# A change to a kernel

A Trainium2 kernel in raw Bass. Each change is traced through the code before it is run; then its result is given, and at the end why.

## The inputs

From the reference program:

~~~python
D_MODEL = 1024
BATCH = 1
SEQ = 512
DEPTH = 2
N_HEADS_A = 4
DIFF_QK_DIM = 64
DIFF_V_DIM = 128
N_HEADS_B = 4
SB_DIM = 64
N_GROUPS_C = 4
SGU_DIM = 64
CHUNK = 128
QBLOCK = 128
WIDTH_A = N_HEADS_A * DIFF_V_DIM
WIDTH_B = N_HEADS_B * SB_DIM
WIDTH_C = N_GROUPS_C * SGU_DIM
D_MIX = WIDTH_A + WIDTH_B + WIDTH_C
IN_WIDTHS = (N_HEADS_A * 2 * DIFF_QK_DIM, N_HEADS_A * 2 * DIFF_QK_DIM, WIDTH_A,
             WIDTH_B, WIDTH_B, WIDTH_B, WIDTH_C, WIDTH_C)
D_IN = 2816
ROPE_THETA = 500000.0
ROPE_DIM = DIFF_QK_DIM // 4
MAX_POS_OFFSET = 1024
MEM_LEN = 256
CROSS_HEADS = 4
CROSS_DIM = 64
CROSS_WIDTH = CROSS_HEADS * CROSS_DIM
N_EXPERT_GROUPS = 4
EXPERTS_PER_GROUP = 4
N_EXPERTS = N_EXPERT_GROUPS * EXPERTS_PER_GROUP
TOP_K_IN_GROUP = 2
D_EXPERT = 512
EPS = 1e-6
kernel_name = "hybrid_diff_stickbreak_sgu_hmoe"
~~~

The reference program's inputs, by name, type and shape:

~~~text
x: float32 [1, 512, 1024]
mem: float32 [1, 256, 1024]
positions: int32 [1, 512]
norm_mix: float32 [2, 1024]
w_in: float32 [2, 1024, 2816]
lam_q1: float32 [2, 64]
lam_k1: float32 [2, 64]
lam_q2: float32 [2, 64]
lam_k2: float32 [2, 64]
subln_a: float32 [2, 128]
norm_b_out: float32 [2, 256]
sgu_norm: float32 [2, 256]
w_spatial: float32 [2, 4, 128, 128]
b_spatial: float32 [2, 4, 128]
norm_c_out: float32 [2, 256]
w_out: float32 [2, 1024, 1024]
norm_cross: float32 [2, 1024]
norm_mem: float32 [2, 1024]
w_cq: float32 [2, 1024, 256]
w_ck: float32 [2, 1024, 256]
w_cv: float32 [2, 1024, 256]
w_co: float32 [2, 256, 1024]
norm_ffn: float32 [2, 1024]
w_group: float32 [2, 1024, 4]
b_group: float32 [2, 4]
w_router: float32 [2, 1024, 16]
b_router: float32 [2, 16]
w_gate: float32 [2, 16, 1024, 512]
w_up: float32 [2, 16, 1024, 512]
w_down: float32 [2, 16, 512, 1024]
norm_final: float32 [1024]
~~~

## The kernel

This version passes the check below. Parts that the changes do not touch are left out, as marked.

~~~python
import math
from contextlib import ExitStack
import numpy as np
import concourse.bass as bass
from concourse import mybir
F32, F32R, BF16, I32 = mybir.dt.float32, mybir.dt.float32r, mybir.dt.bfloat16, mybir.dt.int32
ALU, ACT, AX = mybir.AluOpType, mybir.ActivationFunctionType, mybir.AxisListType
P = 128
D, S, DEPTH, M = 1024, 512, 2, 256
T, C, MT = S // P, D // P, M // P
H = 4
E, G, F = 16, 4, 512
# ... lines 13 to 19 left out
W_IN, W_OUT, W_CQ, W_CO, W_NEXT = 0, 6, 8, 9, 10
def first_piece(l):
    return 2 + l * (12 + 3 * E)
def memory_piece(l):
# ... lines 24 to 29 stand in the diff
    if p < 2:
        return (4, 5)[p]
    l = 0 if p < first_piece(1) else 1
    if p >= expert_piece(l):
        return (p - expert_piece(l) + 4) % SLOTS
    return (p - first_piece(l)) % 4
# ... lines 36 to 42 left out
class Signal:
    def __init__(self, sem, per_layer=0, unit=1):
        self.sem, self.per_layer, self.unit, self.count = sem, per_layer, unit, 0
    def __call__(self, l, k):
        return self.sem, (k + l * self.per_layer) * self.unit
def done(engine, ins, sig):
    ins.then_inc(sig.sem, 1)
    sig.count += 1
    engine.wait_ge(sig.sem, sig.count)
def trunk(nc, x, mem, positions, norm_mix, w_in, lam_q1, lam_k1, lam_q2, lam_k2, subln_a,
# ... lines 53 to 56 left out
    with ctx:
# ... lines 58 to 61 left out
        with nc.sbuf_tensor("ring_r", [P, SLOTS, PW], F32R) as ring_r:
            pass
        ring = sb("ring", [P, SLOTS, PW])
        X = sb("X", [P, T, D])
        with nc.sbuf_tensor("hT_r", [P, 2, C, S], F32R) as hT_r:
            pass
        hT = sb("hT", [P, C, S])
        work = sb("work", [P, 11264])
        xn = sb("xn", [P, T, D])
        kmT = sb("kmT", [P, 2, M])
        vm = sb("vm", [P, MT, 256])
        wsT = sb("wsT", [P, G, P])
        rows = sb("rows", [P, 1172])
        gains = sb("gains", [P, DEPTH, 4, C])
        wr = sb("wr", [P, C, G + E])
        bsp = sb("bsp", [P, G])
        ident = sb("ident", [P, P])
# ... lines 79 to 82 left out
        keep = sb("keep", [P, P])
# ... lines 84 to 99 left out
        gate = sb("gate", [P, 2, T])
# ... lines 101 to 105 left out
        bank = [ctx.enter_context(nc.psum_tensor(f"bank{i}", [P, 512], F32)) for i in range(8)]
# ... lines 107 to 110 left out
        def cut(buf, start, *shape):
            n = int(np.prod(shape))
            v = buf[:, start:start + n]
            if len(shape) == 2:
                return v.rearrange("p (a b) -> p a b", a=shape[0])
            if len(shape) == 3:
                return v.rearrange("p (a b c) -> p a b c", a=shape[0], b=shape[1])
            return v
        aT = cut(work, 0, 8, S)
# ... lines 120 to 126 stand in the diff
        mraw = cut(work, 9216, MT, D)
        mn = cut(work, 4096, MT, D)
        pa0 = [cut(work, 9216, 512), cut(work, 10240, 512), rt[:, 0:512]]
        pa1 = [cut(work, 9728, 512), cut(work, 10752, 512)]
        h_flat = hT[:, :, :].rearrange("p c s -> p (c s)")
        sp_buf = h_flat[:, 0:1280]
# ... lines 133 to 139 stand in the diff
        oc = cut(work, 5120, 2, 256)
        ocT = cut(work, 5632, 2, S)
        xg = cut(work, 0, 2, D)
        xgT = cut(work, 2048, 2, D)
        sg = cut(work, 4096, 2, F)
# ... lines 145 to 152 stand in the diff
        def piece(p):
            return ring[:, slot(p), :]
        def piece_half(p, half, n):
            return piece(p)[:, half * 4 * n:(half + 1) * 4 * n].rearrange("p (c n) -> p c n", n=n)
        def split_half(half, n):
            buf = ring_r[:, SPLIT_SLOTS[half], :]
            return [buf[:, a:a + 4 * n].rearrange("p (c n) -> p c n", n=n) for a in (0, PW // 2)]
        def stat(i, n=1):
            return st[:, i:i + n]
        R_LOG, R_EG, R_E2, R_OG, R_PG, R_EL, R_TMP, R_O1, R_O2, R_GI, R_I, R_PR, R_W = (
            0, 80, 96, 104, 120, 128, 144, 208, 224, 240, 244, 252, 316)
        SS, SEED, TMP = 0, 16, 32
# ... lines 165 to 167 left out
        LAM = 192
        def signal(name, per_layer=0, unit=1):
            return Signal(sem(name), per_layer, unit)
        consts_made, eps_made, mh_done = signal("consts_made"), signal("eps_made"), signal("mh_done")
        wr_loaded = [signal(f"wr_loaded_{l}", unit=16) for l in range(DEPTH)]
        x_loaded, mem_loaded, pos_loaded = signal("x_loaded", unit=16), signal("mem_loaded", unit=16), signal("pos_loaded", unit=16)
        list_cleared = [signal(f"list_cleared_{l}", unit=16) for l in range(DEPTH)]
        list_filled = [signal(f"list_filled_{l}", unit=16) for l in range(DEPTH)]
        piece_loaded = [signal(f"piece_loaded_{i}", 0, 16) for i in range(SLOTS)]
        act_step, dve_step = signal("act_step"), signal("dve_step")
        angles, rope = signal("angles"), signal("rope")
        mem_seed, mem_norm, mem_tp = signal("mem_seed"), signal("mem_norm"), signal("mem_tp")
        mh_stored, mh_loaded = signal("mh_stored", 0, 16), signal("mh_loaded", 1, 16)
        rows_loaded = [signal(f"rows_loaded_{l}", unit=16) for l in range(DEPTH + 1)]
        gains_loaded = signal("gains_loaded", 4, 16)
# ... lines 183 to 189 stand in the diff
        proj, proj_act, proj_dve = signal("proj", 24), signal("proj_act", 20), signal("proj_dve", 8)
        rotated, a_tr, aT_act, aT_dve = signal("rotated", T), signal("a_tr", 8), signal("aT_act", 4), signal("aT_dve", 4)
        ws_tr, ws_ready, c_mm, c_out = signal("ws_tr", 1), signal("ws_ready", 1), signal("c_mm", 2), signal("c_out", 2)
        g_sq, g_ss, g_seed, g_out = (signal(n, 7) for n in ("g_sq", "g_ss", "g_seed", "g_out"))
        lam_sum, lam_exp, lam_ready = signal("lam_sum", 1), signal("lam_exp", 1), signal("lam_ready", 1)
# ... lines 195 to 213 left out
        over_w = [signal(f"over_w_{l}", unit=16) for l in range(DEPTH)]
        over_ids_in = [signal(f"over_ids_in_{l}", unit=16) for l in range(DEPTH)]
        over_go = [signal(f"over_go_{l}") for l in range(DEPTH)]
        over_x = [signal(f"over_x_{l}", unit=16) for l in range(DEPTH)]
        over_y = [signal(f"over_y_{l}", unit=16) for l in range(DEPTH)]
# ... lines 219 to 225 stand in the diff
        block = ctx.enter_context(nc.Block())
        def load_rows(eng, l):
            for n, v in enumerate((lam_q1, lam_q2, lam_k1, lam_k2)):
                a = ROWS["lam"][0] + 64 * n
                eng.dma_start(rows[:, a:a + 64], v[l].partition_broadcast(P)).then_inc(rows_loaded[l].sem, 16)
            for name, v in (("subln", subln_a), ("b_out", norm_b_out), ("sgu", sgu_norm), ("c_out", norm_c_out)):
                a, n = ROWS[name]
                eng.dma_start(rows[:, a:a + n], v[l].partition_broadcast(P)).then_inc(rows_loaded[l].sem, 16)
            a = ROWS["route"][0]
            eng.dma_start(rows[:, a:a + G], b_group[l].partition_broadcast(P)).then_inc(rows_loaded[l].sem, 16)
            eng.dma_start(rows[:, a + G:a + G + E], b_router[l].partition_broadcast(P)).then_inc(rows_loaded[l].sem, 16)
            eng.dma_start(bsp[:, :], b_spatial[l].rearrange("g t -> t g"),
                          allow_slow_non_contiguous=True).then_inc(rows_loaded[l].sem, 16)
            eng.dma_start(wr[:, :, 0:G], w_group[l].rearrange("(p c) g -> p c g", c=C)).then_inc(wr_loaded[l].sem, 16)
# ... lines 240 to 246 stand in the diff
            elif q == 15:
                eng.wait_ge(*o_mm(l, 4))
            elif q >= 3:
                eng.wait_ge(*proj(l, 2 * (q - 1)))
        @block.sync
        def _(sp):
            released = [None] * PIECES
            for l in range(DEPTH):
                m, f, x_ = memory_piece(l), first_piece(l), expert_piece(l)
# ... lines 256 to 261 left out
            def load(p, dst, src, wait=True):
                if TURN[p] and wait:
                    sp.wait_ge(*released[max(q for q in range(p) if slot(q) == slot(p))])
                sp.dma_start(dst, src).then_inc(piece_loaded[slot(p)].sem, 16)
            def wide(p, n):
                return piece(p)[:, 0:C * n].rearrange("p (c n) -> p c n", n=n)
            def columns(w, a, n):
                return w[:, a:a + n].rearrange("(p c) n -> p c n", c=C)
            def memory_weights(l):
                for n, w in enumerate((w_ck, w_cv)):
                    p = memory_piece(l) + n
                    load(p, wide(p, 256), columns(w[l], 0, 256))
            for t in range(T):
                sp.dma_start(X[:, t, :], x[0, t * P:(t + 1) * P, :]).then_inc(x_loaded.sem, 16)
            for l in range(DEPTH):
# ... lines 277 to 284 stand in the diff
                load(f + W_CO, piece(f + W_CO)[:, 0:2 * D], w_co[l].rearrange("(p c) n -> p (c n)", c=2))
                if l + 1 < DEPTH:
                    memory_weights(l + 1)
                sp.wait_ge(*o_mm(l, 8))
# ... lines 289 to 297 left out
                def expert_in_loop(k, a):
                    i, p = 2 * k + a, b + 3 * a - 1
                    sp.wait_ge(*gate_done(l, i - 1))
                    load(p, piece(p), gate_v[i], False)
                    sp.wait_ge(*gate_up(l, i - 1))
                    load(p + 1, piece(p + 1), up_v[i], False)
                    sp.wait_ge(*down(l, 2 * i - 4))
# ... lines 305 to 313 left out
                sp.wait_ge(*pos_ready(l, 1))
                more = sp.value_load(over[0:1, 0:1], min_val=0, max_val=1)
                with sp.If(more > 0):
                    sp.wait_ge(*down(l, 2 * E))
                    with sp.Fori(0, E) as e:
                        with sp.Fori(0, 3) as r:
                            sp.wait_ge(over_pe[l].sem, e * 15 + r * 5 + 1)
                            for n, w in enumerate((gate_v, up_v, down_v)):
                                sp.dma_start(ring[:, n, :], w[e]).then_inc(over_w[l].sem, 16)
                    sp.wait_ge(*over_w[l](0, 3 * OVER))
                    sp.wait_ge(*over_pe[l](0, 5 * OVER + 1))
                sp.end_ifs()
        @block.gpsimd
        def _(pool):
# ... lines 328 to 352 left out
                                 allow_small_or_imprecise_dtypes=True))
            const(nc.gpsimd.memset(zero_i[:, :], 0))
            def combine(l, y):
# ... lines 356 to 366 stand in the diff
                    pool.wait_ge(*ranks(l - 1, 1))
                    pool.wait_ge(*pos_ready(l - 1, 1))
                    load_rows(pool, l)
                else:
                    pool.wait_ge(*mh_done(0, 4))
                    pool.dma_start(mh_dram[:, :], mhT[:, :, :].rearrange("p c m -> p (c m)")).then_inc(mh_stored.sem, 16)
                    pool.wait_ge(*mh_stored(0, 1))
                if l + 1 < DEPTH:
# ... lines 375 to 377 left out
                pool.dma_start(xn_dram[:, :].rearrange("(t p) d -> p t d", p=P), xn[:, :, :]).then_inc(xn_stored.sem, 16)
# ... lines 379 to 416 left out
            pool.wait_ge(*lists_ready(DEPTH - 1, 1))
            pool.dma_start(rows[:, 0:D], norm_final.partition_broadcast(P)).then_inc(rows_loaded[DEPTH].sem, 16)
        @block.scalar
        def _(act):
            def step(ins):
                done(act, ins, act_step)
            def rstd_seed(n, width, sig, at=0):
                step(nc.scalar.activation(stat(SEED + at, n), stat(SS + at, n), ACT.Ln, bias=eps_col[:, :], scale=1.0 / width))
                done(act, nc.scalar.activation(stat(SEED + at, n), stat(SEED + at, n), ACT.Exp, scale=-0.5), sig)
# ... lines 426 to 445 stand in the diff
            for n, g in enumerate((norm_mix, norm_cross, norm_ffn, norm_mem)):
                act.dma_start(gains[:, :, n, :], g.rearrange("l (p c) -> p l c", c=C)).then_inc(gains_loaded.sem, 16)
            nc.scalar.preload_act_table_set("natural_log_exp_and_others")
            act.wait_ge(*mem_loaded(0, 1))
            for t in range(MT):
                step(nc.scalar.activation(mn[:, t, :], mraw[:, t, :], ACT.Square, accum_out=stat(SS + 8 + t)))
            act.wait_ge(*eps_made(0, 1))
            rstd_seed(MT, D, mem_seed, 8)
            act.wait_ge(*x_loaded(0, T))
            for t in range(T):
                norm_tile("mix", t)
# ... lines 457 to 461 left out
            def split_high(l, q):
                p, half, n = split_piece(l, q)
                act.wait_ge(piece_loaded[slot(p)].sem, 16 * (TURN[p] + 1))
                wait_split_free(act, l, q)
                done(act, nc.scalar.activation(split_half(half, n)[0], piece_half(p, half, n), ACT.Copy), w_hi)
            act.wait_ge(*gains_loaded(0, 4))
            for l in range(DEPTH):
                if l == 0:
                    memory_keys(0)
                    act.wait_ge(*kv(0, 4))
                    split_high(0, 0)
                    split_high(0, 1)
# ... lines 474 to 521 stand in the diff
                        act.wait_ge(*a_max(l, i + 1))
                        if i >= 3:
                            act.wait_ge(*a_tp(l, i - 2))
                        for m in range(2):
                            o = pa1[i % 2] if m else pa0[i % 3]
                            done(act, nc.scalar.activation(o[:, 0:n], bank[(2 * i + m) % 3][:, 0:n], ACT.Exp,
                                                           bias=stat(MAXA + 2 * i + m), scale=0.125,
                                                           accum_out=stat(SUMA + 2 * i + m)), a_exp)
# ... lines 530 to 536 left out
                def a_norm(i):
# ... lines 538 to 541 left out
                    if i >= 8 and (i - 8) % H == 0 and (i - 8) // H < T:
                        act.wait_ge(*g_ss(l, 3 + (i - 8) // H))
# ... lines 544 to 616 left out
                def moe_step(k, a, gu=True, dn=True):
                    i = 2 * k + a
                    if dn:
                        act.wait_ge(*act_tp(l, i))
                        nc.scalar.activation(actT[:, (a - 1) % 2, :], bank[7][:, :], ACT.Copy).then_inc(actT_out.sem, 1)
# ... lines 622 to 626 left out
                    if dn:
# ... lines 628 to 630 left out
                        for n in range(2):
                            act.wait_ge(*down(l, 2 * i - 1 + n))
                            nc.scalar.activation(yo[:, s, 512 * n:512 * n + 512], bank[4 + n][:, :], ACT.Copy).then_inc(y_out.sem, 1)
# ... lines 634 to 644 left out
                with act.If(more > 0):
                    act.wait_ge(*y_stored[0](l, E // 2))
                    with act.Fori(0, E) as e:
                        with act.Fori(0, 3) as r:
# ... lines 649 to 653 left out
                            nc.scalar.activation(actT[:, 0, :], bank[7][:, :], ACT.Copy).then_inc(oa, 1)
                            act.wait_ge(over_pe[l].sem, 5 * n + 1 + 5)
                            for q in range(2):
                                nc.scalar.activation(yo[:, 0, 512 * q:512 * q + 512], bank[4 + q][:, :], ACT.Copy).then_inc(oa, 1)
# ... lines 658 to 661 left out
            act.wait_ge(*xn_stored(DEPTH - 1, 1))
            nc.scalar.preload_act_table_set("natural_log_exp_and_others")
            for t in range(T):
                act.wait_ge(*x_moe(DEPTH - 1, 2 * t + 2))
                norm_tile("mix", t)
            for t in range(T):
                act.wait_ge(*out_ready(0, t + 1))
                act.dma_start(out[0, t * P:(t + 1) * P, :], X[:, t, :]).then_inc(out_stored.sem, 16)
            act.wait_ge(*out_stored(0, T))
        @block.vector
        def _(dve):
            def step(ins):
                done(dve, ins, dve_step)
            def scale_(o, i, s1, s2=None, op0=ALU.mult, op1=ALU.add):
                return nc.vector.tensor_scalar(o, i, s1, s2, op0, *([] if s2 is None else [op1]))
            def tt(o, a, b, op=ALU.mult):
                return nc.vector.tensor_tensor(o, a, b, op)
            def newton(n, width, at=0):
                r, t_ = stat(SEED + at, n), stat(TMP + at, n)
                step(scale_(t_, stat(SS + at, n), 1.0 / width, EPS))
                step(tt(t_, t_, r))
                step(tt(t_, t_, r))
                step(scale_(t_, t_, -0.5, 1.5))
                step(tt(r, r, t_))
            def norm_tile(l, name, t):
# ... lines 687 to 700 stand in the diff
                    if c < C - 1:
                        ins.then_inc(dve_step.sem, 1)
                        dve_step.count += 1
                done(dve, ins, norm_dve["mix"])
            def split_low(l, q):
                p, half, n = split_piece(l, q)
                hi, lo = split_half(half, n)
                dve.wait_ge(*w_hi(l, q + 1))
                wait_split_free(dve, l, q)
                done(dve, tt(lo, piece_half(p, half, n), hi.bitcast(F32), ALU.subtract), w_lo)
            def norm_evac_tile(l, name, g, t, b):
                dve.wait_ge(*norm_tp[name](l, 2 * t + 1))
                done(dve, tt(hT[:, 0:4, t * P:(t + 1) * P], bank[b][:, :].rearrange("p (c s) -> p c s", c=4),
                             gains[:, l, g, 0:4][:, :, None].broadcast_to([P, 4, P])), norm_dve[name])
            def group_sums(l, k, tmp, n):
                dve.wait_ge(*g_sq(l, k + 1))
                done(dve, nc.vector.tensor_reduce(stat(SS, n), tmp, AX.X, ALU.add), g_ss)
            def group_scale(l, k, view, n, width, outer, gain, inner, factor=1.0):
                dve.wait_ge(*g_seed(l, k + 1))
                newton(n, width)
                r = stat(SEED, n)
                if outer:
                    r = r.rearrange("p (t g) -> p t g", t=outer)[:, :, :, None].broadcast_to([P, outer, n // outer, width])
                    step(tt(view, view, r))
                    done(dve, tt(inner, inner, gain[:, None, :].broadcast_to([P, outer, inner.shape[2]])), g_out)
                else:
                    step(tt(view, view, r[:, :, None].broadcast_to([P, n, width])))
                    done(dve, nc.vector.scalar_tensor_tensor(view, view, factor, gain[:, None, :].broadcast_to([P, n, width]),
                                                             ALU.mult, ALU.mult), g_out)
            def row(name):
                a, n = ROWS[name]
                return rows[:, a:a + n]
# ... lines 733 to 763 left out
            def memory_gain(l, src):
                done(dve, tt(mg[:, :, :], src[:, :, :], gains[:, l, 3, :][:, :, None].broadcast_to([P, C, M])), mg_ready)
# ... lines 766 to 769 left out
            dve.wait_ge(*gains_loaded(0, 4))
            memory_gain(0, mhT)
            for t in range(T):
# ... lines 773 to 803 stand in the diff
                    si = cs[:, 1, t, :][:, None, :].broadcast_to([P, 16, HALF])
                    q = [cut(rot[:, n, :], 0, 16, HALF) for n in range(4)]
                    step(tt(q[0], lo, co))
                    step(tt(q[1], hi, si))
                    step(tt(q[2], hi, co))
# ... lines 809 to 845 stand in the diff
                        dve.wait_ge(*a_scores(l, i + 1))
                        for m in range(2):
                            step(nc.vector.reduce_max(stat(MAXA + 2 * i + m), bank[(2 * i + m) % 3][:, 0:n], AX.X))
                        done(dve, scale_(stat(MAXA + 2 * i, 2), stat(MAXA + 2 * i, 2), -0.125), a_max)
# ... lines 850 to 1035 left out
                def moe_step(k, a, gu=True, xt=True):
                    i = 2 * k + a
                    if xt:
                        for half in range(2):
                            dve.wait_ge(*xg_tp(l, 2 * (i + 1) + half + 1))
                            evac_rows(half, (a + 1) % 2).then_inc(xg_out.sem, 1)
# ... lines 1042 to 1056 left out
                with dve.If(more > 0):
                    with dve.Fori(0, E) as e:
                        with dve.Fori(0, 3) as r:
                            n, od = 3 * e + r, over_dve[l].sem
                            for half in range(2):
                                dve.wait_ge(over_pe[l].sem, 5 * n + 1 + half + 1)
                                evac_rows(half, 0).then_inc(od, 1)
# ... lines 1064 to 1079 stand in the diff
                return nc.tensor.matmul(o, w, v, start=first, stop=last)
            def use(p, k=0):
                pe.wait_ge(piece_loaded[slot(p)].sem, 16 * (TURN[p] + 1 + k))
            def wide(p, n):
                return piece(p)[:, 0:C * n].rearrange("p (c n) -> p c n", n=n)
            def norm_tile(l, name, t, banks):
                pe.wait_ge(*norm_xn[name](l, t + 1))
                for half in range(2):
                    for c in range(4):
                        ins = nc.tensor.transpose(bank[banks[half]][:, c * P:(c + 1) * P], xn[:, t, 4 * half + c::C], ident[:, :])
                    ins.then_inc(norm_tp[name].sem, 1)
            def normed(l, name):
                pe.wait_ge(*norm_act[name](l, T))
                pe.wait_ge(*norm_dve[name](l, T))
# ... lines 1094 to 1120 left out
            for j in range(4):
                for c in (2 * j, 2 * j + 1):
                    for t in range(MT):
                        ins = nc.tensor.transpose(bank[j][:, (c % 2) * M + t * P:(c % 2) * M + (t + 1) * P], mn[:, t, c::C], ident[:, :])
                ins.then_inc(mem_tp.sem, 1)
            pe.wait_ge(*mh_done(0, 4))
            memory_keys(0)
            memory_values(0)
            pe.wait_ge(*k_out(0, 2))
# ... lines 1130 to 1181 stand in the diff
                    if i < U:
                        t, h = i // H, i % H
                        n = P * (t + 1)
# ... lines 1185 to 1244 left out
                pe.wait_ge(*lam_ready(l, 1))
# ... lines 1246 to 1248 left out
                pe.wait_ge(*g_out(l, 7))
# ... lines 1250 to 1253 left out
                for g in range(2):
                    for half in range(2):
                        if g == 0:
                            pe.wait_ge(*mixT_lo(l, 4 * half + 4))
                        pe.wait_ge(*w_lo(l, 12 + 2 * g + half + 1))
# ... lines 1259 to 1285 left out
                for i in range(T + 4):
# ... lines 1287 to 1328 left out
                    if 0 <= t < T:
                        if t >= 2:
                            pe.wait_ge(*norm_act["ffn"](l, t - 1))
                            pe.wait_ge(*norm_dve["ffn"](l, t - 1))
# ... lines 1333 to 1366 left out
                def moe_step(k, a, gu=True, xt=True, dn=True):
# ... lines 1368 to 1370 left out
                    if gu:
# ... lines 1372 to 1375 left out
                        product(bank[bk][:, :], xgT[:, s, :], wide(p, 512), C).then_inc(gate_done.sem, 1)
# ... lines 1377 to 1388 left out
                    if gu:
                        use(p + 1, k)
                        product(bank[bk + 1][:, :], xgT[:, s, :], wide(p + 1, 512), C).then_inc(gate_up.sem, 1)
# ... lines 1392 to 1456 left out
~~~

## The check

Each version is built for the chip and then run in the instruction-level simulator with its race detector on. The run must end, and the outputs must be finite and agree with the reference within bounds. A version can fail by a data race, a semaphore race, a deadlock, NaN or inf, wrong values, a read of memory that it has not written, or a refusal by the build. The simulator fills memory that was never written with NaN and refuses most reads of bytes that still belong to an earlier tile. The race detector takes semaphore waits and drains, with what follows from them, as order. Queue order serves between TensorE's matmuls and transposes, except in the row-tile case below; on another engine it does not order a compute instruction's write after an earlier compute instruction's read, whatever the distance. It also counts as data races, when nothing orders them, two engines on one PSUM bank and 32-partition quadrant, reads included; two matmuls from different row tiles of one tiling mode into one bank and quadrant; and two Pool instructions in which different Q7 cores both read or both write the same 16 partitions, the cores being counted from each operand's start partition. A wait on an engine's compute instruction covers its earlier compute instructions. Most reads of SBUF or PSUM bytes last written under another tensor's name are refused, padding included.

## Change 1, to the kernel above

~~~diff
--- before.py
+++ after.py
@@ -24,6 +24,7 @@
     return first_piece(l - 1) + W_NEXT if l else 0
 def expert_piece(l):
     return first_piece(l) + (12 if l + 1 < DEPTH else 10)
+ORDER = (4, 5, 0, 1, 2, 3)
 PIECES = expert_piece(DEPTH - 1) + 3 * E
 SPLIT_SLOTS = (4, 5)
 def slot(p):
@@ -120,7 +121,8 @@
         bT = cut(work, 4096, 4, S)
         av = cut(work, 6144, T, 512)
         bv = cut(work, 8192, T, 256)
-        rot = cut(work, 9216, 4, 128)
+        rot = cut(work, 4096, 4, 128)
+        sq_c = cut(work, 4608, 1024)
         cuv = cut(work, 9216, T, 512)
         mhT = cut(work, 0, C, M)
         mg = cut(work, 9216, C, M)
@@ -133,7 +135,6 @@
         w_buf = h_flat[:, 1280:2560]
         pT = cut(h_flat, 2560, 2, 512)
         sq = h_flat[:, 3584:4096]
-        sq_big = h_flat[:, 0:1024]
         cqT = cut(work, 0, 2, S)
         pc = cut(work, 1024, 2, H, M)
         pcT = cut(work, 3072, 2, 1024)
@@ -145,8 +146,7 @@
         act_ = cut(work, 5120, 2, F)
         actT = cut(work, 6144, 2, F)
         yo = cut(work, 7168, 2, D)
-        sq_moe = cut(work, 0, D)
-        yg = h_flat
+        yg = cut(work, 3072, 2 * T, D)
         hot = h_flat[:, 0:512].bitcast(BF16).rearrange("p (k t s) -> p k t s", k=2, t=T)
         ids_b = h_flat[:, 512:640].bitcast(BF16).rearrange("p (k w t e) -> p k w t e", k=2, w=2, t=T)
         wsp = cut(rt, 0, G, P)
@@ -183,7 +183,7 @@
         norm_seed = {n: signal(f"norm_{n}_seed", T) for n in ("mix", "cross", "ffn")}
         norm_xn = {n: signal(f"norm_{n}_xn", T) for n in norm_seed}
         norm_tp = {n: signal(f"norm_{n}_tp", 2 * T) for n in norm_seed}
-        norm_act = {n: signal(f"norm_{n}_act", T) for n in norm_seed}
+        norm_act = {n: signal(f"norm_{n}_act", C * T if n == "mix" else T) for n in norm_seed}
         norm_dve = {n: signal(f"norm_{n}_dve", T) for n in norm_seed}
         mg_ready, kv, k_out, v_out = signal("mg_ready", 1), signal("kv", 4), signal("k_out", 2), signal("v_out", 2)
         w_hi, w_lo, half_used = signal("w_hi", 16), signal("w_lo", 16), signal("half_used", 8)
@@ -219,7 +219,7 @@
         over_pe = [signal(f"over_pe_{l}") for l in range(DEPTH)]
         over_act = [signal(f"over_act_{l}") for l in range(DEPTH)]
         over_dve = [signal(f"over_dve_{l}") for l in range(DEPTH)]
-        pair_loaded = [signal(f"pair_loaded_{i}", 2, 16) for i in range(4)]
+        pair_loaded = [signal(f"pair_loaded_{i}", 2, 16) for i in range(T)]
         x_moe, out_ready, out_stored = signal("x_moe", 2 * T), signal("out_ready"), signal("out_stored", unit=16)
         y_first = y_dram[0:E * P, :].rearrange("(e s) d -> e s d", e=E)
         y_over = y_dram[E * P:E * S, :].rearrange("(e r s) d -> e r s d", e=E, r=3)
@@ -240,7 +240,7 @@
             eng.dma_start(wr[:, :, G:G + E], w_router[l].rearrange("(p c) g -> p c g", c=C)).then_inc(wr_loaded[l].sem, 16)
             eng.dma_start(wsp[:, :, :], w_spatial[l].rearrange("g t s -> t g s")).then_inc(wr_loaded[l].sem, 16)
         def split_piece(l, q):
-            return first_piece(l) + q // 2, q % 2, 256 if q // 2 == 5 else 512
+            return first_piece(l) + q // 2, q % 2, 256 if q // 2 == 1 else 512
         def wait_split_free(eng, l, q):
             if q % 2 == 0 and q >= 2:
                 eng.wait_ge(*half_used(l, q // 2))
@@ -277,8 +277,10 @@
                 f, b = first_piece(l), expert_piece(l)
                 if l == 0:
                     memory_weights(0)
-                for n in range(6):
-                    load(f + n, wide(f + n, 512 if n < 5 else 256), columns(w_in[l], 512 * n, 512 if n < 5 else 256))
+                for n, g in enumerate(ORDER):
+                    if l and n == 3:
+                        sp.wait_ge(*pair_loaded[T - 1](l - 1, 2))
+                    load(f + n, wide(f + n, 512 if g < 5 else 256), columns(w_in[l], 512 * g, 512 if g < 5 else 256))
                 for n in range(2):
                     load(f + W_OUT + n, wide(f + W_OUT + n, 512), columns(w_out[l], 512 * n, 512))
                 load(f + W_CQ, wide(f + W_CQ, 256), columns(w_cq[l], 0, 256))
@@ -356,11 +358,9 @@
                 pool.wait_ge(*y_stored[0](l, E // 2))
                 pool.wait_ge(*y_stored[1](l, E // 2))
                 for n in range(2 * T):
-                    if n >= 4:
-                        pool.wait_ge(*x_moe(l, n - 3))
-                    pool.indirect_dma_start(out=yg[:, (n % 4) * D:(n % 4 + 1) * D], out_offset=None, in_=y,
+                    pool.indirect_dma_start(out=yg[:, n, :], out_offset=None, in_=y,
                                             in_offset=bass.IndirectOffsetOnAxis(ap=pos_y[:, n:n + 1], axis=0)
-                                            ).then_inc(pair_loaded[n % 4].sem, 16)
+                                            ).then_inc(pair_loaded[n // 2].sem, 16)
             for l in range(DEPTH):
                 if l:
                     pool.wait_ge(*logits(l - 1, 1))
@@ -426,20 +426,28 @@
             def norm_tile(name, t):
                 step(nc.scalar.activation(xn[:, t, :], X[:, t, :], ACT.Square, accum_out=stat(SS + t)))
                 rstd_seed(1, D, norm_seed[name], t)
+            def norm_high_tile(l, t):
+                for c in range(C):
+                    act.wait_ge(*norm_tp["mix"](l, 2 * t + 1 + c // 4))
+                    ins = nc.scalar.activation(hT_r[:, 0, c, t * P:(t + 1) * P], bank[2 * t + c // 4][:, (c % 4) * P:(c % 4 + 1) * P],
+                                               ACT.Copy, scale=gains[:, l, 0, c:c + 1])
+                    ins.then_inc(norm_act["mix"].sem, 1)
+                    norm_act["mix"].count += 1
             def norm_evac_tile(l, name, g, t, b):
-                o = hT_r[:, 0, :, :] if name == "mix" else hT
                 act.wait_ge(*norm_tp[name](l, 2 * t + 2))
                 for c in range(4, C):
-                    ins = nc.scalar.activation(o[:, c, t * P:(t + 1) * P], bank[b][:, (c - 4) * P:(c - 3) * P], ACT.Copy,
+                    ins = nc.scalar.activation(hT[:, c, t * P:(t + 1) * P], bank[b][:, (c - 4) * P:(c - 3) * P], ACT.Copy,
                                                scale=gains[:, l, g, c:c + 1])
                     if c < C - 1:
                         ins.then_inc(act_step.sem, 1)
                         act_step.count += 1
                 done(act, ins, norm_act[name])
+            def group_seed(l, k, n, width):
+                act.wait_ge(*g_ss(l, k + 1))
+                rstd_seed(n, width, g_seed)
             def group_norm(l, k, src, tmp, n, width):
                 done(act, nc.scalar.activation(tmp, src, ACT.Square), g_sq)
-                act.wait_ge(*g_ss(l, k + 1))
-                rstd_seed(n, width, g_seed)
+                group_seed(l, k, n, width)
             act.dma_start(mraw[:, :, :], mem[0].rearrange("(t p) d -> p t d", p=P)).then_inc(mem_loaded.sem, 16)
             act.dma_start(pos_i[:, :], positions[0].rearrange("(t p) -> p t", p=P),
                           allow_slow_non_contiguous=True).then_inc(pos_loaded.sem, 16)
@@ -474,48 +482,57 @@
                 else:
                     nc.scalar.preload_act_table_set("natural_log_exp_and_others")
                     act.wait_ge(*xn_stored(l - 1, 1))
+                    split_high(l, 0)
+                    split_high(l, 1)
                     for t in range(T):
-                        if t < 2:
-                            split_high(l, t)
                         act.wait_ge(*x_moe(l - 1, 2 * t + 2))
                         norm_tile("mix", t)
                         if t:
-                            norm_evac_tile(l, "mix", 0, t - 1, 2 * t - 1)
+                            norm_high_tile(l, t - 1)
                 for t in range(T) if l == 0 else (T - 1,):
-                    norm_evac_tile(l, "mix", 0, t, 2 * t + 1)
+                    norm_high_tile(l, t)
+                squares = sq_c.rearrange("p (t n) -> p t n", t=T)
+                split_high(l, 2)
+                for t in range(T):
+                    act.wait_ge(*proj_dve(l, t + 1))
+                    done(act, nc.scalar.activation(cuv[:, t, 0:256], bank[t][:, 256:512], ACT.Gelu_apprx_tanh), proj_act)
+                split_high(l, 3)
+                split_high(l, 4)
+                for t in range(T):
+                    act.wait_ge(*proj(l, 4 + t + 1))
+                    done(act, nc.scalar.activation(cuv[:, t, 256:512], bank[4 + t][:, 0:256], ACT.Gelu_apprx_tanh), proj_act)
+                split_high(l, 5)
                 if l == 0:
                     act.wait_ge(*angles(0, 1))
                     done(act, nc.scalar.activation(cs[:, :, :, :], cs[:, :, :, :], ACT.Sin), rope)
-                for g in range(6):
-                    if g < 5:
-                        split_high(l, 2 * g + 2)
-                    for t in range(T):
-                        if g < 2:
-                            act.wait_ge(*proj(l, 4 * g + t + 1))
-                            done(act, nc.scalar.activation(xn[:, t, 512 * g:512 * g + 512], bank[4 * g + t][:, :], ACT.Copy), proj_act)
-                        elif g == 3:
-                            act.wait_ge(*proj(l, 12 + t + 1))
-                            done(act, nc.scalar.activation(bT[:, t, :], bank[4 + t][:, :], ACT.Copy,
-                                                           scale=0.125 if t < 2 else 1.0), proj_act)
-                        elif g == 4:
-                            act.wait_ge(*proj_dve(l, 4 + t + 1))
-                            done(act, nc.scalar.activation(cuv[:, t, 0:256], bank[t][:, 256:512], ACT.Gelu_apprx_tanh), proj_act)
-                        elif g == 5:
-                            act.wait_ge(*proj(l, 20 + t + 1))
-                            done(act, nc.scalar.activation(cuv[:, t, 256:512], bank[4 + t][:, 0:256], ACT.Gelu_apprx_tanh), proj_act)
-                    if g < 5:
-                        split_high(l, 2 * g + 3)
                 nc.scalar.preload_act_table_set("natural_log_exp_and_others")
-                if l == 0:
-                    act.wait_ge(*mh_stored(0, 1))
+                group_norm(l, 0, cuv[:, :, 256:512], squares, 16, 64)
+                split_high(l, 6)
+                for t in range(T):
+                    act.wait_ge(*proj(l, 8 + t + 1))
+                    done(act, nc.scalar.activation(xn[:, t, 0:512], bank[t][:, :], ACT.Copy), proj_act)
+                split_high(l, 7)
+                act.wait_ge(*lam_sum(l, 1))
+                done(act, nc.scalar.activation(stat(LAM + 2, 2), stat(LAM, 2), ACT.Exp), lam_exp)
+                split_high(l, 8)
+                act.wait_ge(*c_out(l, 2))
+                done(act, nc.scalar.activation(squares, cuv[:, :, 0:256], ACT.Square), g_sq)
+                for t in range(T):
+                    act.wait_ge(*proj(l, 12 + t + 1))
+                    done(act, nc.scalar.activation(xn[:, t, 512:1024], bank[4 + t][:, :], ACT.Copy), proj_act)
+                split_high(l, 9)
+                group_seed(l, 1, 16, 64)
+                split_high(l, 10)
+                split_high(l, 11)
+                act.wait_ge(*rotated(l, T))
+                for t in range(T):
+                    act.wait_ge(*proj(l, 20 + t + 1))
+                    done(act, nc.scalar.activation(bT[:, t, :], bank[4 + t][:, :], ACT.Copy,
+                                                   scale=0.125 if t < 2 else 1.0), proj_act)
                 for cc in range(0, 8, 2):
                     act.wait_ge(*a_tr(l, cc + 1))
                     done(act, nc.scalar.activation(aT[:, cc, :], bank[cc][:, :], ACT.Copy), aT_act)
-                group_norm(l, 0, cuv[:, :, 256:512], sq_big.rearrange("p (t n) -> p t n", t=T), 16, 64)
-                act.wait_ge(*lam_sum(l, 1))
-                done(act, nc.scalar.activation(stat(LAM + 2, 2), stat(LAM, 2), ACT.Exp), lam_exp)
-                act.wait_ge(*c_out(l, 2))
-                group_norm(l, 1, xn[:, :, 768:1024], sq_big.rearrange("p (t n) -> p t n", t=T), 16, 64)
+                act.wait_ge(*g_out(l, 2))
                 def a_step(i):
                     if i < U:
                         t, n = i // H, P * (i // H + 1)
@@ -687,14 +704,11 @@
                 dve.wait_ge(*norm_seed[name](l, t + 1))
                 newton(1, D, t)
                 done(dve, scale_(xn[:, t, :], X[:, t, :], stat(SEED + t)), norm_xn[name])
-            def norm_split_tile(l, t):
+            def norm_low_tile(l, t):
                 s = slice(t * P, (t + 1) * P)
-                dve.wait_ge(*norm_tp["mix"](l, 2 * t + 1))
-                step(tt(hT_r[:, 0, 0:4, s], bank[2 * t][:, :].rearrange("p (c s) -> p c s", c=4),
-                        gains[:, l, 0, 0:4][:, :, None].broadcast_to([P, 4, P])))
                 for c in range(C):
-                    if c == 4:
-                        dve.wait_ge(*norm_act["mix"](l, t + 1))
+                    if c % 4 == 0:
+                        dve.wait_ge(*norm_act["mix"](l, C * t + c + 4))
                     ins = nc.vector.scalar_tensor_tensor(hT_r[:, 1, c, s], bank[2 * t + c // 4][:, (c % 4) * P:(c % 4 + 1) * P],
                                                          gains[:, l, 0, c:c + 1], hT_r[:, 0, c, s].bitcast(F32),
                                                          ALU.mult, ALU.subtract)
@@ -773,31 +787,50 @@
                 norm_tile(0, "mix", t)
             memory_values(0)
             for l in range(DEPTH):
-                if l:
-                    for t in range(T):
-                        norm_tile(l, "mix", t)
-                        if t < 2:
-                            split_low(l, t)
-                        if t:
-                            norm_split_tile(l, t - 1)
-                else:
+                if l == 0:
                     split_low(0, 0)
                     split_low(0, 1)
                     dve.wait_ge(*mh_stored(0, 1))
-                for t in range(T) if l == 0 else (T - 1,):
-                    norm_split_tile(l, t)
-                if l == 0:
+                    for t in range(T):
+                        norm_low_tile(0, t)
                     rotary_angles()
                 dve.wait_ge(*rows_loaded[l](0, 11))
                 a = ROWS["lam"][0]
                 step(tt(rot[:, 0, :], rows[:, a:a + 128], rows[:, a + 128:a + 256]))
                 done(dve, nc.vector.tensor_reduce(stat(LAM, 2), cut(rot[:, 0, :], 0, 2, 64), AX.X, ALU.add), lam_sum)
-                for q in range(2, 6):
+                squares = sq_c.rearrange("p (n d) -> p n d", d=64)
+                split_low(l, 2)
+                for t in range(T):
+                    dve.wait_ge(*proj(l, t + 1))
+                    done(dve, nc.vector.tensor_copy(bv[:, t, :], bank[t][:, 0:256]), proj_dve)
+                split_low(l, 3)
+                split_low(l, 4)
+                dve.wait_ge(*ws_tr(l, 1))
+                done(dve, tt(wsT[:, :, :], bank[0][:, :].rearrange("p (g t) -> p g t", g=G),
+                             keep[:, None, :].broadcast_to([P, G, P])), ws_ready)
+                split_low(l, 5)
+                group_sums(l, 0, squares, 16)
+                group_scale(l, 0, cuv[:, :, 256:512].rearrange("p t (g d) -> p t g d", g=G), 16, 64, T, row("sgu"), cuv[:, :, 256:512])
+                for q in (6, 7, 8):
                     split_low(l, q)
+                for j in range(2):
+                    dve.wait_ge(*c_mm(l, j + 1))
+                    u2 = cuv[:, 2 * j:2 * j + 2, 0:256]
+                    vu = cuv[:, 2 * j:2 * j + 2, 256:512]
+                    ps = bank[j][:, :].rearrange("p (t g d) -> p t g d", t=2, g=G)
+                    step(tt(vu.rearrange("p t (g d) -> p t g d", g=G), ps,
+                            bsp[:, None, :, None].broadcast_to([P, 2, G, 64]), ALU.add))
+                    done(dve, tt(u2, u2, vu), c_out)
+                group_sums(l, 1, squares, 16)
+                split_low(l, 9)
+                dve.wait_ge(*g_seed(l, 2))
+                newton(16, 64)
+                c4 = cuv[:, :, 0:256].rearrange("p t (g d) -> p t g d", g=G)
+                step(tt(c4, c4, stat(SEED, 16).rearrange("p (t g) -> p t g", t=T)[:, :, :, None].broadcast_to([P, T, G, 64])))
                 if l == 0:
                     dve.wait_ge(*rope(0, 1))
                 for t in range(T):
-                    dve.wait_ge(*proj_act(l, 4 + t + 1))
+                    dve.wait_ge(*proj_act(l, 12 + t + 1))
                     v = xn[:, t, :].rearrange("p (n d) -> p n d", d=64)
                     lo, hi = v[:, :, 0:HALF], v[:, :, HALF:ROPE_DIM]
                     co = cs[:, 0, t, :][:, None, :].broadcast_to([P, 16, HALF])
@@ -809,37 +842,19 @@
                     step(tt(q[3], lo, si))
                     step(tt(lo, q[0], q[1], ALU.subtract))
                     done(dve, tt(hi, q[2], q[3], ALU.add), rotated)
-                split_low(l, 6)
-                for t in range(T):
-                    dve.wait_ge(*proj(l, 8 + t + 1))
-                    done(dve, nc.vector.tensor_copy(av[:, t, :], bank[t][:, :]), proj_dve)
-                for q in (7, 8, 9, 10):
-                    split_low(l, q)
+                split_low(l, 10)
+                dve.wait_ge(*lam_exp(l, 1))
+                lam_init = 0.8 - 0.6 * math.exp(-0.3 * l)
+                step(tt(stat(LAM + 4), stat(LAM + 2), stat(LAM + 3), ALU.subtract))
+                done(dve, scale_(stat(LAM + 5), stat(LAM + 4), -1.0, -lam_init), lam_ready)
                 for t in range(T):
                     dve.wait_ge(*proj(l, 16 + t + 1))
-                    done(dve, nc.vector.tensor_copy(bv[:, t, :], bank[t][:, 0:256]), proj_dve)
+                    done(dve, nc.vector.tensor_copy(av[:, t, :], bank[t][:, :]), proj_dve)
                 split_low(l, 11)
                 for cc in range(1, 8, 2):
                     dve.wait_ge(*a_tr(l, cc + 1))
                     done(dve, nc.vector.tensor_copy(aT[:, cc, :], bank[cc][:, :]), aT_dve)
-                dve.wait_ge(*ws_tr(l, 1))
-                done(dve, tt(wsT[:, :, :], bank[3][:, :].rearrange("p (g t) -> p g t", g=G),
-                             keep[:, None, :].broadcast_to([P, G, P])), ws_ready)
-                group_sums(l, 0, sq_big.rearrange("p (n d) -> p n d", d=64), 16)
-                group_scale(l, 0, cuv[:, :, 256:512].rearrange("p t (g d) -> p t g d", g=G), 16, 64, T, row("sgu"), cuv[:, :, 256:512])
-                dve.wait_ge(*lam_exp(l, 1))
-                lam_init = 0.8 - 0.6 * math.exp(-0.3 * l)
-                step(tt(stat(LAM + 4), stat(LAM + 2), stat(LAM + 3), ALU.subtract))
-                done(dve, scale_(stat(LAM + 5), stat(LAM + 4), -1.0, -lam_init), lam_ready)
-                for j in range(2):
-                    dve.wait_ge(*c_mm(l, j + 1))
-                    mix4 = xn[:, 2 * j:2 * j + 2, 768:1024]
-                    ps = bank[6 + j][:, :].rearrange("p (t g d) -> p t g d", t=2, g=G)
-                    step(tt(mix4.rearrange("p t (g d) -> p t g d", g=G), ps,
-                            bsp[:, None, :, None].broadcast_to([P, 2, G, 64]), ALU.add))
-                    done(dve, tt(mix4, mix4, cuv[:, 2 * j:2 * j + 2, 0:256]), c_out)
-                group_sums(l, 1, sq_big.rearrange("p (n d) -> p n d", d=64), 16)
-                group_scale(l, 1, xn[:, :, 768:1024].rearrange("p t (g d) -> p t g d", g=G), 16, 64, T, row("c_out"), xn[:, :, 768:1024])
+                done(dve, tt(xn[:, :, 768:1024], cuv[:, :, 0:256], row("c_out")[:, None, :].broadcast_to([P, T, 256])), g_out)
                 def a_step(i):
                     if i < U:
                         n = P * (i // H + 1)
@@ -1064,16 +1079,23 @@
                             dve.wait_ge(over_act[l].sem, 4 * n + 1)
                             tt(act_[:, 0, :], sg[:, 0, :], bank[1][:, :]).then_inc(od, 1)
                 dve.end_ifs()
-                for n in range(2 * T):
-                    t, c = n // 2, n % 2
-                    dve.wait_ge(*pair_loaded[n % 4](l, n // 4 + 1))
-                    done(dve, nc.vector.scalar_tensor_tensor(X[:, t, :], yg[:, (n % 4) * D:(n % 4 + 1) * D], gate[:, c, t:t + 1],
-                                                             X[:, t, :], ALU.mult, ALU.add), x_moe)
-            for t in range(T):
-                norm_tile(DEPTH, "mix", t)
-                if t == 0:
-                    dve.wait_ge(*rows_loaded[DEPTH](0, 1))
-                done(dve, tt(X[:, t, :], xn[:, t, :], rows[:, 0:D]), out_ready)
+                if l + 1 < DEPTH:
+                    split_low(l + 1, 0)
+                    split_low(l + 1, 1)
+                for t in range(T + 2):
+                    if t < T:
+                        dve.wait_ge(*pair_loaded[t](l, 2))
+                        for c in range(2):
+                            done(dve, nc.vector.scalar_tensor_tensor(X[:, t, :], yg[:, 2 * t + c, :], gate[:, c, t:t + 1],
+                                                                     X[:, t, :], ALU.mult, ALU.add), x_moe)
+                    if 0 < t <= T:
+                        norm_tile(l + 1, "mix", t - 1)
+                        if l + 1 == DEPTH:
+                            if t == 1:
+                                dve.wait_ge(*rows_loaded[DEPTH](0, 1))
+                            done(dve, tt(X[:, t - 1, :], xn[:, t - 1, :], rows[:, 0:D]), out_ready)
+                    if t > 1 and l + 1 < DEPTH:
+                        norm_low_tile(l + 1, t - 2)
         @block.tensor
         def _(pe):
             def mm(o, w, v, first=True, last=True):
@@ -1130,52 +1152,59 @@
             pe.wait_ge(*v_out(0, 2))
             for l in range(DEPTH):
                 f, b = first_piece(l), expert_piece(l)
-                for t in range(T):
-                    norm_tile(l, "mix", t, (2 * t, 2 * t + 1))
-                normed(l, "mix")
-                for g in range(6):
+                norm_tile(l, "mix", 0, (0, 1))
+                norm_tile(l, "mix", 1, (2, 3))
+                for s, g in enumerate(ORDER):
                     n = 256 if g == 5 else 512
                     for half in range(2):
-                        pe.wait_ge(*w_lo(l, 2 * g + half + 1))
+                        pe.wait_ge(*w_lo(l, 2 * s + half + 1))
+                        if half and s == 1:
+                            pe.wait_ge(*wr_loaded[l](0, 3))
+                            pe.wait_ge(*proj_act(l, 1))
+                            for k in range(G):
+                                ins = nc.tensor.transpose(bank[0][:, k * P:(k + 1) * P], wsp[:, k, :], ident[:, :])
+                            ins.then_inc(ws_tr.sem, 1)
+                        if half and s == 3:
+                            pe.wait_ge(*proj_act(l, 10))
+                            pe.wait_ge(*g_out(l, 1))
+                            for t in range(T):
+                                for k in range(G):
+                                    o = (t % 2) * 256 + k * 64
+                                    ins = mm(bank[t // 2][:, o:o + 64], wsT[:, k, :], cuv[:, t, 256 + k * 64:320 + k * 64])
+                                if t % 2:
+                                    ins.then_inc(c_mm.sem, 1)
                         for t in range(T):
-                            j = 4 * g + t
+                            j = 4 * s + t
                             if half == 0:
-                                if 2 <= g < 4:
+                                if s == 0:
+                                    pe.wait_ge(*norm_dve["mix"](l, t + 1))
+                                elif s >= 2:
                                     pe.wait_ge(*proj_act(l, j - 7))
-                                elif g == 4:
-                                    pe.wait_ge(*proj_dve(l, j - 15))
-                                elif g == 5:
-                                    pe.wait_ge(*proj_act(l, j - 11))
+                                if s == 2 and t == 0:
+                                    pe.wait_ge(*ws_ready(l, 1))
+                                if s == 4 and t < 2:
+                                    pe.wait_ge(*c_out(l, t + 1))
                             if g == 3:
                                 ins = split_product(bank[j % 8][:, :], slice(0, S), half, n, t * P)
                             else:
                                 ins = split_product(bank[j % 8][:, 0:n], slice(t * P, (t + 1) * P), half, n)
                             if half:
                                 ins.then_inc(proj.sem, 1)
+                            elif s == 0 and t < 2:
+                                norm_tile(l, "mix", t + 2, (2 * t + 4, 2 * t + 5))
                         if half == 0:
                             ins.then_inc(half_used.sem, 1)
                 pe.wait_ge(*rotated(l, T))
                 for cc in range(8):
-                    pe.wait_ge(*proj_act(l, 12 + cc + 1))
+                    if cc < 4:
+                        pe.wait_ge(*proj_dve(l, 4 + cc + 1))
+                    else:
+                        pe.wait_ge(*proj_act(l, 12 + cc + 1))
                     for t in range(T):
                         ins = nc.tensor.transpose(bank[cc][:, t * P:(t + 1) * P], xn[:, t, cc * P:(cc + 1) * P], ident[:, :])
                     ins.then_inc(a_tr.sem, 1)
-                pe.wait_ge(*wr_loaded[l](0, 3))
-                pe.wait_ge(*aT_dve(l, 2))
-                for g in range(G):
-                    ins = nc.tensor.transpose(bank[3][:, g * P:(g + 1) * P], wsp[:, g, :], ident[:, :])
-                ins.then_inc(ws_tr.sem, 1)
-                pe.wait_ge(*ws_ready(l, 1))
-                pe.wait_ge(*g_out(l, 1))
                 pe.wait_ge(*aT_act(l, 4))
                 pe.wait_ge(*aT_dve(l, 4))
-                for t in range(T):
-                    for g in range(G):
-                        o = (t % 2) * 256 + g * 64
-                        ins = mm(bank[6 + t // 2][:, o:o + 64], wsT[:, g, :], cuv[:, t, 256 + g * 64:320 + g * 64])
-                    if t % 2:
-                        ins.then_inc(c_mm.sem, 1)
-                pe.wait_ge(*c_out(l, 2))
                 if l == 0:
                     pe.wait_ge(*consts_made(0, 16))
                 def a_step(i):
~~~

### Trace

1. The hunks in order.
 - `ORDER` gives positions s=0..5 the groups 4,5,0,1,2,3.
 - `rot` moves to work 4096..4608; `sq_c` is work 4608..5632; `sq_big` and `sq_moe` go.
 - `yg` moves from hT to work 3072..11264, eight rows of 1024.
 - `norm_act["mix"]` counts C*T=32 a layer; `pair_loaded` is per tile.
 - `split_piece` has width 256 at position 1. SP loads follow `ORDER`, with a wait at n=3 of layer 1.
 - Pool issues eight gathers without `x_moe` waits.
 - ACT gains `norm_high_tile` and `group_seed`, and the projection evacuations are reordered.
 - DVE gains `norm_low_tile`, the reordered body, and a combine merged with the next norm.
 - PE interleaves norm transposes, `ws_tr` (bank 0) and `c_mm` (banks 0, 1) with the projections.

2. Memory map. `hT_r` is [P,2,C,S], while `hT`, allocated over its start, holds only C*S=4096 words, and `work` follows. So `hT_r[:,1]` is work 0..4096. Does `yg[:,0,:]` (3072..4096) collide with the low half, c=6,7? Its only reader is the DVE combine at t=0, ended by `done(..., x_moe)`. The first low write is `norm_low_tile(l + 1, 0)` at t=2. The other rows lie above 4096. Closed.

3. Gathers against the expert buffers. Rows of `yg` cover the upper half of xgT, sg, act_, actT and yo. Pool waits `y_stored[0]` and `y_stored[1]` at E//2, so both yo slots have been read. Those stores follow y_out, which follows the last `down`; the PE reads of xgT and actT precede that, and DVE's reads of sg feed it. The overflow branch's Pool lines are left out, but the gather must already follow `y_over` to read it. mg at 9216 for layer 1 uses pieces in slots 2 and 3, which experts reload early, so its PE reads precede the last `down`.

4. `pair_loaded`. Gathers n=2t and 2t+1 both increment semaphore t. DVE waits `(l, 2)`: 32 in layer 0, 64 in layer 1. The Trainium skill's DMA page warns that a partial count shared by two DMAs proves nothing; here the wait takes the full sum of both. SP's `pair_loaded[T - 1](0, 2)` is 32, and layer 1's increments need experts that SP loads afterwards. Closed.

5. Layer 1 handoff, checked for a cycle. ACT splits pieces 0 and 1 before any `x_moe`. These write slots 4 and 5, last held by expert pieces 42 and 43 (expert 14 up and expert 13 down); ACT has already waited for the final `down`. DVE's `split_low` needs only those.
 - DVE t=0: combine 0. t=1: combine 1, norm 0 (seed from ACT after x_moe 2). t=2: combine 2, norm 1, low 0, needing `norm_act` 4 and 8.
 - ACT t=1: norm 1, high 0, needing norm_tp from PE tile 0, which needs norm_xn 1 from DVE t=1.
 - PE: tiles 0 and 1, `w_lo` 1, norm_dve 1, product 0, then transposes of tile 2, needing norm_xn 3 from DVE t=3. DVE t=3 needs high 1, fed by PE tile 1.
 - DVE t=5: low 3 needs PE tile 3, issued after product 1, needing norm_dve 2.
 Every arrow points backwards.

6. Banks in the norm. Tile t transposes into banks 2t and 2t+1. DVE reads bank 2t only after norm_act 8t+4, when ACT is on bank 2t+1, and bank 2t+1 after 8t+8. Product 0 in bank 0 and product 1 in bank 1 follow norm_dve 1; bank 2 needs tile 1 and follows norm_dve 3. At s=1 banks 4..7 held tiles 2 and 3, released by norm_dve 4. PE's reads of the high half are covered because DVE itself waited for ACT. Closed.

7. Projection banks. Position s uses banks 0-3 when even, 4-7 when odd. ACT's proj_act order is cu 1-4, cv 5-8, q 9-12, k 13-16, b 17-20. PE waits `proj_act(j-7)`: 1..4 at s=2, 5..8 at s=3, 9..12 at s=4, 13..16 at s=5. cu waits proj_dve, so proj_act 1 covers both readers of bank 0.
 - `ws_tr` writes bank 0 after proj_act 1; s=2, t=0 waits `ws_ready`.
 - `c_mm` writes banks 0 and 1 after proj_act 10; s=4 waits c_out 1 and 2. The open groups of s=3 are in banks 4-7, so no accumulation bits are disturbed.
 - Final transposes: banks 0-3 wait proj_dve 5..8, banks 4-7 proj_act 17..20. Closed.

8. Split slots. Even q from 2 waits half_used(q//2); odd q from 3 to 13 waits proj(2(q-1)): q=3 gives 4, q=11 gives 20. Both count positions, so reordering preserves them, and width 256 at position 1 matches SP's `512 if g < 5 else 256`.

9. Deadlock inside the layer. ACT's group_norm 0 waits g_ss 1, which DVE reaches after split_low 5 (w_hi 6, already issued). DVE's split_low 8 needs w_hi 9, issued after lam_exp and half_used 4; PE s=3 half 0 needs w_lo 7 and proj_act 5..8. c_mm needs w_lo 8, proj_act 10 and g_out 1. ACT's c_out 2 follows. split_high 11 needs proj 20, which needs w_lo 10, and DVE does split_low 9 before waiting g_seed 2. `rotated` needs proj_act 16, done by ACT before its own wait. No cycle.

10. C path in place. DVE overwrites v tiles 2j and 2j+1 after c_mm j+1, whose matmuls already read them; the second pair is untouched until c_mm 2. The u product, square, sums, scale and gain keep the formula. The last write goes to xn 768:1024 after a_tr 8, so the transposes of k columns have finished. ACT waits g_out 2 afterwards. bsp belongs to the eleven `rows_loaded` loads, waited earlier. `keep` is read after DVE's `mh_stored` wait, as before; Pool makes it in left-out lines.

11. Scratch reuse. bT (4096..6144) covers rot and sq_c. ACT writes bT only after rotated T; DVE's last sq_c read precedes that. ACT rewrites sq_c after c_out 2, later than group_sums 0. Stats SS are rewritten after g_seed 1, SEED after g_ss 2. In layer 0, mn at 4096 has been transposed, and cuv over mg follows PE's memory values.

12. Was ACT's removed `mh_stored` wait needed? ACT's first write in work 0..4096 is aT, after a_tr, after `rotated`, and DVE waited mh_stored before its low tiles. Covered.

13. The tail: final norm tile t-1 follows x_moe, and rows_loaded[DEPTH] is waited before the first gain. X is overwritten only after ACT's square has fed the seed.

14. No fault found. The riskiest new access is `yg` row 0 over the low half of hT_r, closed by the combine at t=0 preceding the low write at t=2 with `done`. Left-out lines (rotary angles, overflow, memory for layer 1) leave some doubt. The forecast is a pass.

Verdict before the run: it passes the check (chance of passing: 83 in 100).

### Result

The version passed the check.

## Why change 1 passed

A near version failed with a data race:

~~~text
PsumBankConflict: PSUM bank conflict (core 0): DVE READ(bank0) and the earlier Activation READ(bank0) both use PSUM bank 0, partitions 0-31, and nothing orders them: the earlier instruction is Activation instruction #44 and engine DVE is only synchronized with Activation instructions through #41.
Prior Instruction I-928 : ACT Activation wait:S[norm_mix_tp]>=1 out=[dt.float32r@hT_r_set+1536:[[8192, 128], [1, 128]]] in=[dt.float32@bank0_set+384:[[512, 128], [1, 128]], 0, dt.float32@gains_set+3:[[64, 128], [1, 1]], 0] func=ActivationFunctionType.Copy  update:S[norm_mix_act]++1
[cut]
~~~

From that version to this one:

~~~diff
--- before.py
+++ after.py
@@ -708,5 +708,6 @@
                 s = slice(t * P, (t + 1) * P)
                 for c in range(C):
-                    dve.wait_ge(*norm_act["mix"](l, C * t + c + 1))
+                    if c % 4 == 0:
+                        dve.wait_ge(*norm_act["mix"](l, C * t + c + 4))
                     ins = nc.vector.scalar_tensor_tensor(hT_r[:, 1, c, s], bank[2 * t + c // 4][:, (c % 4) * P:(c % 4 + 1) * P],
                                                          gains[:, l, 0, c:c + 1], hT_r[:, 0, c, s].bitcast(F32),
~~~

The easiest place to break is the pair `norm_high_tile` and `norm_low_tile`, which both read the transposed tile from `bank[2 * t + c // 4]`. ACT reads columns c=0..3 from one bank and c=4..7 from the next, incrementing `norm_act["mix"]` once per column. DVE waits at c=0 for C * t + 4 and at c=4 for C * t + 8, so ACT has finished all four reads of a bank before DVE's first read of it. For tile 0 those values are 4 and 8.

The near version waited for `C * t + c + 1`. That ordered the data in `hT_r` column by column, but let DVE start at count 1. The message shows it: the ACT read at bank0+384 with gain 3 is c=3 of tile 0, instruction #44, while DVE was synchronized only through #41, three instructions earlier, which fits c=0.

The deciding rule stands in the message and in the Trainium skill's PSUM page: two engines may not use one bank and 32-partition quadrant at once, reads against reads included, even in disjoint columns. That page reports wrong read data and status 1004 on trn2, so a chip run of the near version would be at risk (not run). PE's later writes wait for `norm_dve["mix"]`, which follows DVE's last read of the tile.

The trace in hindsight. The forecast was right. Step 6 decided it: DVE reads bank 2t only after count 8t+4 and bank 2t+1 only after 8t+8, exactly what the near version lacked. Step 14 ranked `yg` row 0 over the low half as the riskiest access instead; the near run points to the bank hand-over. One detail of step 5 is false: `split_high(l, 0)` and `split_high(l, 1)` do not split pieces 0 and 1 but the two halves of the layer's first piece, since `split_piece` takes `q // 2` as the piece and `q % 2` as the half; the slots written, 4 and 5, are as the step says, so its conclusion stands. Step 3 on the overflow branch and step 10 on `keep` rested on left-out lines. The pass settles for the simulator the doubts on rotary angles and on memory for layer 1; whether the overflow branch was taken is not shown.

To carry over. When two engines evacuate the same PSUM bank and the second also consumes the first's output, check that the second waits for the first's last read of that bank, not merely for the column it needs, since reads by two engines in one bank and quadrant collide too.
